# A change to a kernel

A Trainium2 kernel in raw Bass. Each change is traced through the code before it is run; then its result is given, and at the end why.

## The inputs

From the reference program:

~~~python
D_MODEL = 1024
BATCH = 1
SEQ = 512
DEPTH = 2
DEC_BATCH = 8
DEC_SEQ = 8
PAST_LEN = 4096
PAGE_SIZE = 128
N_MIXERS = 2
N_A_LAYERS = (DEPTH + 1) // 2
N_B_LAYERS = DEPTH // 2
HEAD_SIZE = 64
RWKV_HEADS = D_MODEL // HEAD_SIZE
DECAY_LORA = 64
AAA_LORA = 64
GATE_LORA = 128
GN_EPS = 6.4e-4
CONV_WIDTH = 31
LN_EPS = 1e-5
N_KEYS = 128
N_EXPERTS = N_KEYS * N_KEYS
PEER_HEADS = 8
PEER_TOPK = 16
PEER_DQ = 256
PEER_DK_HALF = PEER_DQ // 2
PEER_BLOCK = 128
RMS_EPS = 1e-6
kernel_name = "rwkv7_conformerconv_peer_hybrid_step"
_drawn_inputs = setup_inputs
def setup_inputs(seed: int = 0) -> dict:
    key = jax.random.key(seed)
    ks = iter(jax.random.split(key, 64))
    f32 = jnp.float32
    nrm = lambda shape, scale: jax.random.normal(next(ks), shape, f32) * scale
    D, A, Bn = D_MODEL, N_A_LAYERS, N_B_LAYERS
    H, N = RWKV_HEADS, HEAD_SIZE
    return {
        "x_prompt": nrm((BATCH, SEQ, D), 1.0),
        "x_sample": nrm((DEC_BATCH, DEC_SEQ, D), 1.0),
        "state_wkv": nrm((A, DEC_BATCH, H, N, N), 0.5),
        "state_shift": nrm((A, DEC_BATCH, D), 1.0),
        "state_conv": nrm((Bn, DEC_BATCH, CONV_WIDTH - 1, D), 0.5),
        "rwkv_mu": jax.random.uniform(next(ks), (A, 6, D), f32),
        "rwkv_w_rkv": nrm((A, 3, D, D), D ** -0.5),
        "rwkv_w0": nrm((A, D), 0.5) - 1.0,
        "rwkv_w1": nrm((A, D, DECAY_LORA), D ** -0.5),
        "rwkv_w2": nrm((A, DECAY_LORA, D), 0.5 * DECAY_LORA ** -0.5),
        "rwkv_a0": nrm((A, D), 0.1),
        "rwkv_a1": nrm((A, D, AAA_LORA), D ** -0.5),
        "rwkv_a2": nrm((A, AAA_LORA, D), 0.5 * AAA_LORA ** -0.5),
        "rwkv_g1": nrm((A, D, GATE_LORA), D ** -0.5),
        "rwkv_g2": nrm((A, GATE_LORA, D), GATE_LORA ** -0.5),
        "rwkv_k_k": 0.85 + nrm((A, D), 0.05),
        "rwkv_k_a": 1.0 + nrm((A, D), 0.05),
        "rwkv_r_k": nrm((A, H, N), 0.1),
        "rwkv_ln_w": 1.0 + nrm((A, D), 0.05),
        "rwkv_ln_b": nrm((A, D), 0.01),
        "rwkv_w_o": nrm((A, D, D), D ** -0.5),
        "conv_w_pw1": nrm((Bn, D, 2 * D), D ** -0.5),
        "conv_b_pw1": nrm((Bn, 2 * D), 0.01),
        "conv_w_dw": nrm((Bn, CONV_WIDTH, D), CONV_WIDTH ** -0.5),
        "conv_b_dw": nrm((Bn, D), 0.01),
        "conv_ln_g": 1.0 + nrm((Bn, D), 0.05),
        "conv_ln_b": nrm((Bn, D), 0.01),
        "conv_w_pw2": nrm((Bn, D, D), D ** -0.5),
        "conv_b_pw2": nrm((Bn, D), 0.01),
        "norm_mix": 1.0 + nrm((DEPTH, D), 0.05),
        "norm_ffn": 1.0 + nrm((DEPTH, D), 0.05),
        "peer_w_q": nrm((DEPTH, D, PEER_HEADS * PEER_DQ), D ** -0.5),
        "peer_sub_keys": nrm((DEPTH, PEER_HEADS, 2, N_KEYS, PEER_DK_HALF), PEER_DK_HALF ** -0.5),
        "peer_u": nrm((DEPTH, N_EXPERTS, D), D ** -0.5),
        "peer_v": nrm((DEPTH, N_EXPERTS, D), PEER_HEADS ** -0.5),
        "norm_final": 1.0 + nrm((D,), 0.05),
    }
def setup_inputs(seed=0):
    import zlib
    import numpy as np
    out = dict(_drawn_inputs(seed))
    spreads = {}
    factors = {'rwkv_ln_b': 2.774,
     'conv_b_pw1': 4.516,
     'conv_b_dw': 3.308,
     'conv_ln_b': 4.989,
     'conv_b_pw2': 3.636}
    for name, (base, spread) in spreads.items():
        noise = np.random.default_rng([zlib.crc32(name.encode()), seed]).standard_normal(out[name].shape)
        drawn = base * np.exp(spread * noise) if base else spread * noise
        out[name] = __import__('jax').numpy.asarray(drawn.astype(out[name].dtype))
    for name, factor in factors.items():
        out[name] = (out[name] * factor).astype(out[name].dtype)
    return out
~~~

## The kernel

This version passes the check below. Parts that the changes do not touch are left out, as marked.

~~~python
import concourse.bass as bass
from concourse import mybir
from contextlib import ExitStack
import numpy as np
F32 = mybir.dt.float32
U32 = mybir.dt.uint32
ALU = mybir.AluOpType
ACT = mybir.ActivationFunctionType
AX = mybir.AxisListType
P = 128
D = 1024
C = D // P
T = 512
SB, ST = 8, 8
NS = SB * ST
N = T + NS
HALF = N // 2
NB = T // P
HD = 64
TAPS = 31
PAST = TAPS - 1
HEADS, TOPK, NKEYS = 8, 16, 128
KAPPA = float(np.exp(-0.5))
RMS_EPS, GN_EPS, LN_EPS = 1e-6, 6.4e-4, 1e-5
LEVELS = 7
# ... lines 26 to 32 left out
class Steps:
    def __init__(self, sem, names, start=0, a_pass_ahead=False):
        self.sem, self.names, self.next = sem, list(names), 0
        self.start = len(self.names) if a_pass_ahead else start
    def value(self, name, i=0):
        return i * len(self.names) + (self.start + self.names.index(name) + 1)
    def all_before(self, i):
        return i * len(self.names) + self.start
    def before(self, name, i):
        assert self.start == len(self.names)
        return i * len(self.names) + (self.names.index(name) + 1)
    def begin(self, engine):
        assert self.start and self.next == 0
        engine.sem_inc(self.sem, self.start)
    def at(self, name):
        assert self.names[self.next] == name, (name, self.names[self.next])
        self.next = (self.next + 1) % len(self.names)
        return self.sem
class Region:
    def __init__(self, tensor, at=0):
        self.tensor, self.at = tensor, at
    def cut(self, *shape, parts=P, dtype=F32):
        n = int(np.prod(shape))
        view = self.tensor[0:parts, self.at:self.at + n]
        self.at += n
        assert self.at <= self.tensor.shape[1], (self.at, self.tensor.shape)
        if dtype != F32:
            view = view.bitcast(dtype)
        if len(shape) == 2:
            view = view.rearrange("p (a b) -> p a b", b=shape[1])
        if len(shape) == 3:
            view = view.rearrange("p (a b c) -> p a b c", b=shape[1], c=shape[2])
        return view
def halves(view):
    return view.rearrange("p (a b) -> p a b", b=HALF)
def of_banks(psum, bank, parts=slice(0, P)):
    return psum[parts, bank:bank + 2, 0:HALF]
def unsq(view, axis, n):
    return view.unsqueeze(axis).to_broadcast(list(view.shape[:axis]) + [n] + list(view.shape[axis:]))
def rmsnorm(nc, K, gain, out, store=None, ahead=()):
    n = K.name()
    act_s = Steps(K.sem(f"{n}_act"), [f"square{c}" for c in range(C)] + ["root"])
    pe_s = Steps(K.sem(f"{n}_pe"), [f"summed{c}" for c in range(C)])
    dve_s = Steps(K.sem(f"{n}_dve"), [f"scaled{c}" for c in range(C)])
# ... lines 77 to 128 left out
def time_mix_inputs(nc, K, I, h, xx, xm, hid_wa, hid_g, loaded):
# ... lines 130 to 134 left out
    dve_s = Steps(K.sem(f"{n}_dve"), mixes)
    pe_s = Steps(K.sem(f"{n}_pe"), [f"used{m}_{k}" for m in (3, 4, 5) for k in range(C)])
    tmp = [K.small[:, 0:N], K.small[:, N:2 * N]]
    with nc.Block() as block:
# ... lines 139 to 144 left out
        def _(dve):
# ... lines 146 to 154 left out
            for m in (3, 4, 5):
                for k in range(C):
                    if q >= 2:
                        dve.wait_ge(pe_s.sem, q - 1)
                    dve.scalar_tensor_tensor(out=tmp[q % 2], in0=xx[:, k, :],
                                                        scalar=K.par[:, MU0 + m, k:k + 1], in1=h[:, k, :],
                                                        op0=ALU.mult, op1=ALU.add).then_inc(dve_s.at(f"mixed{m}_{k}"), 1)
# ... lines 162 to 179 left out
        def _(act):
            act.activation(new_shift[:, :, 0:1], h[:, :, T - 1:T], ACT.Copy)
            act.activation(new_shift[:, :, 1:], h[:, :, T:N].rearrange("p c (b t) -> p c b t", t=ST)[:, :, :, ST - 1],
                           ACT.Copy)
            act.drain().then_inc(rows_ready, 1)
            act.wait_ge(pe_s.sem, pe_s.value(f"used3_{C - 1}"))
            act.activation(halves(hid_wa[0:64, :]), of_banks(K.ps, 0, slice(0, 64)), ACT.Tanh)
            act.wait_ge(pe_s.sem, pe_s.value(f"used4_{C - 1}"))
            act.activation(halves(hid_wa[64:P, :]), of_banks(K.ps, 2, slice(64, P)), ACT.Copy)
            act.wait_ge(pe_s.sem, pe_s.value(f"used5_{C - 1}"))
# ... lines 190 to 198 stand in the diff
    low2 = R.cut(2, P)
    prm, ln = R.cut(NPAR), R.cut(2, 2)
    sc, esc = R.cut(3 * NB + SB), R.cut(2, 3 * NB + SB)
    ptok = R.cut(3, NB, P)
    l_at = R.at
    L, L_low, X = R.cut(2, NB, HD), R.cut(2, NB, HD), R.cut(2, NB, HD)
    R.cut(3, P)
    x_end = R.at
    XT, XTd = R.cut(2, NB, P), R.cut(2, NB, HD)
    g_at = R.at
    G, RB, RK = (R.cut(2, NB, P) for _ in range(3))
    g_s = [f(), f()]
# ... lines 211 to 218 stand in the diff
    sy1, sy2 = Q2.cut(2, NS, parts=NS), Q2.cut(2, NS, parts=NS)
    sr_tok, su_tok = Q2.cut(P, parts=NS), Q2.cut(P, parts=NS)
    assert Q2.at <= x_end
# ... lines 222 to 232 left out
    wl = [K.sem(f"wkv_w{j}") for j in range(3)]
    low_loaded, prm_loaded, state_loaded = (K.sem(f"wkv_{x}_loaded") for x in ("low", "prm", "state"))
    p_stored, s_stored, zeroed = (K.sem(f"wkv_{x}") for x in ("p_stored", "s_stored", "zeroed"))
    def passes(front, steps):
        names = [f"{x}.0" for x in front.split()]
        for i in range(C):
            for x in steps:
                n = i + x.startswith("+") - x.startswith("-")
# ... lines 241 to 257 stand in the diff
                  + [f"gram{x}{e}" for x in ("G", "RB", "RK") for e in range(2)]
                  + [f"XT{l}_{e}" for l in range(1, LEVELS - 2) for e in range(2)] + ["-y"]
                  + [f"XT{LEVELS - 2}_{e}" for e in range(2)] + ["-s_state"] + [f"XT{LEVELS - 1}_{e}" for e in range(2)]
                  + "s_gram state0 +logs s_X1 state1 +kf s_X2 state2 s_RT state3 +kk s_y s_exp +rk yc +factors s_prod".split()))
    pool_s = Steps(K.sem("wkv_pool"), passes("", ["s_copies"]
# ... lines 263 to 276 stand in the diff
        def _(sp):
            weight = (1, 0, 2)
            def load_state(i):
                for e in range(2):
                    q = of_head(e)
# ... lines 282 to 289 left out
            for j, m in enumerate(weight):
                sp.dma_start(K.w[j], I["w_rkv"][m]).then_inc(wl[j], 16)
            sp.wait_ge(zeroed, 1)
            load_state(0)
            for i in range(C):
                if i < C - 1:
                    for j, name in enumerate(("k1", "r1", "v1")):
                        sp.wait_ge(pe_s.sem, pe_s.value(f"{name}.{i}"))
                        sp.dma_start(K.w[j], I["w_rkv"][3 * (i + 1) + weight[j]]).then_inc(wl[j], 16)
                    sp.wait_ge(act_s.sem, act_s.value(f"k1.{i}"))
# ... lines 300 to 322 left out
        def _(pe):
            def project(n, src, j, h, name):
                for k in range(C):
                    last = pe.matmul(ps[:, 2 + h, 0:HALF], K.w[j][:, k, :], src[:, k, of_half(h)], start=k == 0, stop=k == C - 1)
                    if k == C - 1:
                        last.then_inc(pe_s.at(f"{name}{h}.{n}"), 1)
                    yield
# ... lines 330 to 352 stand in the diff
                yield
                pe.wait_ge(act_s.sem, act_s.value(f"r0.{n}"))
                norm_sums(n, 0)
                yield
                pe.wait_ge(act_s.sem, act_s.value(f"n1.{n}"))
                yield from project(n, xm[0], 1, 1, "r")
                pe.wait_ge(wl[2], n * 16 + 16)
                pe.wait_ge(act_s.sem, act_s.value(f"n0.{n}"))
                yield from project(n, xm[2], 2, 0, "v")
                pe.wait_ge(act_s.sem, act_s.value(f"r1.{n}"))
# ... lines 363 to 372 left out
            def tokens(i, name, src, bank):
                for b in range(NB):
                    last = pe.transpose(ps[:, bank, b * P:(b + 1) * P], src[:, b * P:(b + 1) * P], K.ident)
                last.then_inc(pe_s.at(f"{name}.{i}"), 1)
            for _ in front(0):
                pass
            for i in range(C):
                ahead = front(i + 1) if i < C - 1 else iter(())
                def fill(count):
                    for _ in range(count):
                        next(ahead, None)
# ... lines 384 to 388 left out
                pe.wait_ge(act_s.sem, act_s.value(f"v1.{i}"))
# ... lines 390 to 397 left out
                bank = {("G", 0): 0, ("G", 1): 1, ("RB", 0): 2, ("RB", 1): 6, ("RK", 0): 3, ("RK", 1): 7}
                for name, left, right in (("G", kt, at), ("RB", bt, rt), ("RK", kt, rt)):
# ... lines 400 to 404 left out
                    if name == "RK":
                        pe.wait_ge(act_s.sem, act_s.value(f"gram_L1.{i}"))
                    for b in range(NB):
                        t = slice(b * P, (b + 1) * P)
                        for e in range(2):
                            last = pe.matmul(ps[:, bank[name, e], t], left[of_head(e), t], right[of_head(e), t], start=True, stop=True)
# ... lines 411 to 461 stand in the diff
                        pe.wait_ge(dve_s.sem, dve_s.value(f"state{b - 1}.{i}"))
                    pe.matmul(ps[:, 0, 0:P], at[:, t], sc_state[b % 2], start=True, stop=False)
                    for e in range(2):
                        q = of_head(e)
                        last = pe.matmul(ps[:, 0, q], G[:, e, b, :], ptok[:, 2, b, q], start=False, stop=e == 1)
                    last.then_inc(pe_s.at(f"R{b}.{i}"), 1)
                def rows_U(b):
                    pe.wait_ge(act_s.sem, act_s.value(f"R{b}.{i}"))
                    if b == 0:
                        pe.wait_ge(pool_s.sem, pool_s.value(f"XT_sides.{i}"))
# ... lines 472 to 495 left out
                def sample_d(l):
                    pe.wait_ge(act_s.sem, act_s.value(f"s_y{l}.{i}"))
                    for e in range(2):
                        last = pe.matmul(ps[0:NS, 4, e * NS:(e + 1) * NS], sX[:, e, :], sy1[:, e, :], start=True, stop=True)
                    for e in range(2) if l < SLEVELS - 1 else ():
# ... lines 501 to 510 stand in the diff
                last.then_inc(pe_s.at(f"s_tok.{i}"), 1)
                for j, (left, right) in enumerate(((at, bt), (bt, at), (kt, at), (bt, rt), (kt, rt))):
                    for e in range(2):
                        q = of_head(e)
                        last = pe.matmul(ps[0:NS, 5 + e, j * NS:(j + 1) * NS], left[q, T:N], right[q, T:N],
                                         start=True, stop=True)
                        if j == 4:
                            last.then_inc(pe_s.at(f"s_gram{e}.{i}"), 1)
                fill(1)
# ... lines 520 to 526 stand in the diff
                sample_d(1)
# ... lines 528 to 542 stand in the diff
                    pe.matmul(ps[:, 5 + h, :], s_factors[:, 0:2].rearrange("p a b -> p (a b)"), s_state[:, 4 * h:4 * h + 4, :], start=True, stop=True)
                for e in range(2):
# ... lines 545 to 550 stand in the diff
                fill(3)
                pe.wait_ge(dve_s.sem, dve_s.value(f"s_RT.{i}"))
                for e in range(2):
# ... lines 554 to 560 stand in the diff
                pe.matmul(ps[:, 4, 0:NS], s_rows[NS:P, :], K.ident[NS:P, NS:P], start=True, stop=False)
                for e in range(2):
                    q = of_head(e)
                    pe.matmul(ps[q, 4, 0:NS], su_tok[:, q], sRB[:, e, :], start=False, stop=False)
                    last = pe.matmul(ps[q, 4, 0:NS], stok[0:NS, 1, q], sRK[:, e, :], start=False, stop=True)
                last.then_inc(pe_s.at(f"s_Y.{i}"), 1)
                fill(4)
# ... lines 568 to 571 left out
                last.then_inc(pe_s.at(f"mean.{i}"), 1)
# ... lines 573 to 578 left out
                last.then_inc(pe_s.at(f"s_S.{i}"), 1)
# ... lines 580 to 582 left out
                last.then_inc(pe_s.at(f"var.{i}"), 1)
        @block.scalar
        def _(act):
# ... lines 586 to 589 left out
            def key(n, h):
                act.wait_ge(pe_s.sem, pe_s.value(f"k{h}.{n}"))
                act.activation(k_s[:, of_half(h)], ps[:, 2 + h, 0:HALF], ACT.Copy)
                act.activation(sq[:, of_half(h)], ps[:, 2 + h, 0:HALF], ACT.Square, scale=prm[:, K_K:K_K + 1]).then_inc(act_s.at(f"k{h}.{n}"), 1)
            def receptance(n, h):
                act.wait_ge(pe_s.sem, pe_s.value(f"r{h}.{n}"))
                act.activation(r_s[:, of_half(h)], ps[:, 2 + h, 0:HALF], ACT.Copy).then_inc(act_s.at(f"r{h}.{n}"), 1)
# ... lines 597 to 599 left out
            def value(n, h):
                act.wait_ge(pe_s.sem, pe_s.value(f"v{h}.{n}"))
                act.activation(v_s[:, of_half(h)], ps[:, 2 + h, 0:HALF], ACT.Copy).then_inc(act_s.at(f"v{h}.{n}"), 1)
            def exps(n, part):
                if part == 0:
                    act.wait_ge(dve_s.sem, dve_s.value(f"logs.{n}"))
                    act.activation(e_pos, cum, ACT.Exp, scale=-KAPPA)
                if part == 1:
                    act.activation(e_neg, cum, ACT.Exp, scale=KAPPA)
                if part == 2:
# ... lines 610 to 619 stand in the diff
            key_norm(0, 1)
            key_norm(0, 0)
# ... lines 622 to 624 left out
            for i in range(C):
                n, more = i + 1, i < C - 1
                act.wait_ge(pe_s.sem, pe_s.value(f"g.{i}"))
                act.activation(halves(g_s[i % 2]), of_banks(ps, 4), ACT.Copy).then_inc(act_s.at(f"g.{i}"), 1)
                for e, bank in enumerate((6, 7)):
                    act.wait_ge(pe_s.sem, pe_s.value(f"gram_L{e}.{i}"))
# ... lines 631 to 645 stand in the diff
                    act.wait_ge(pe_s.sem, pe_s.value(f"R{b}.{i}"))
                    act.activation(r_tok, ps[:, 0, 0:P], ACT.Copy).then_inc(act_s.at(f"R{b}.{i}"), 1)
                def rows_U(b):
                    act.wait_ge(pe_s.sem, pe_s.value(f"U{b}.{i}"))
                    act.activation(u_tok, ps[:, 0, P:2 * P], ACT.Copy).then_inc(act_s.at(f"U{b}.{i}"), 1)
                def sample_y(b):
                    act.wait_ge(pe_s.sem, pe_s.value(f"s_y{b}.{i}"))
                    last = act.activation(sy1, ps[0:NS, 7, 0:2 * NS].rearrange("p (e f) -> p e f", f=NS), ACT.Copy)
                    if b < SLEVELS - 1:
                        last = act.activation(sy2, ps[0:NS, 7, 2 * NS:4 * NS].rearrange("p (e f) -> p e f", f=NS), ACT.Copy)
# ... lines 656 to 670 stand in the diff
                if more:
                    key(n, 1)
                    exps(n, 0)
                sample_y(2)
                rows_R(2)
                if more:
                    exps(n, 1)
# ... lines 678 to 687 left out
                act.wait_ge(pe_s.sem, pe_s.value(f"s_U.{i}"))
                act.activation(su_tok, ps[0:NS, 7, 0:P], ACT.Copy).then_inc(act_s.at(f"s_U.{i}"), 1)
# ... lines 690 to 692 left out
                act.activation(y_s[:, 0:T], ps[:, 1, :], ACT.Copy).then_inc(act_s.at(f"Y.{i}"), 1)
# ... lines 694 to 697 left out
                act.wait_ge(pe_s.sem, pe_s.value(f"var.{i}"))
                act.activation(halves(sd), of_banks(ps, 0), ACT.Sqrt, bias=K.eps[:, 1:2], scale=1.0 / HD).then_inc(act_s.at(f"sd.{i}"), 1)
        @block.vector
        def _(dve):
            tt, ts, stt = dve.tensor_tensor, dve.tensor_scalar, dve.scalar_tensor_tensor
            dve.memset(s_state, 0.0).then_inc(zeroed, 1)
            dve.memset(XT, 0.0)
            def logs(n):
                dve.wait_ge(prm_loaded, n * 16 + 16)
                dve.tensor_copy(ln[:, n % 2], prm[:, LN_W:LN_W + 2])
                dve.wait_ge(act_s.sem, act_s.value(f"w1.{n}"))
                dve.tensor_tensor_scan(cum, K.reset, sg, 0.0, ALU.mult, ALU.add)
                dve.drain()
                blocks = cum[:, 0:T].rearrange("p (b t) -> p b t", t=P)
# ... lines 712 to 719 left out
                tt(lprev, cum, sg, ALU.subtract).then_inc(dve_s.at(f"logs.{n}"), 1)
            def rated_key(n):
                dve.wait_ge(act_s.sem, act_s.value(f"k1.{n}"))
                ts(kf, av, 1.0, prm[:, K_A:K_A + 1], ALU.subtract, ALU.mult)
                dve.drain()
                stt(out=kf, in0=kf, scalar=1.0, in1=k_s, op0=ALU.add, op1=ALU.mult).then_inc(dve_s.at(f"kf.{n}"), 1)
# ... lines 726 to 728 left out
            def norm_floor(n):
                dve.wait_ge(act_s.sem, act_s.value(f"n0.{n}"))
# ... lines 731 to 735 left out
            def bonus_terms(n):
                dve.wait_ge(act_s.sem, act_s.value(f"r1.{n}"))
                stt(out=rk, in0=r_s, scalar=prm[:, R_K:R_K + 1], in1=kf, op0=ALU.mult, op1=ALU.mult).then_inc(dve_s.at(f"rk.{n}"), 1)
            def make_factors(n):
                dve.wait_ge(act_s.sem, act_s.value(f"exps.{n}"))
# ... lines 741 to 747 left out
            def new_sample_state(i):
# ... lines 749 to 751 left out
                tt(s_state, s_state, unsq(esc[:, i % 2, 3 * NB:3 * NB + SB], 2, P), ALU.mult).then_inc(dve_s.at(f"s_state.{i}"), 1)
# ... lines 753 to 781 left out
            for i in range(C):
                n, more = i + 1, i < C - 1
                behind = last_norm(i - 1) if i else iter(())
                dve.wait_ge(act_s.sem, act_s.value(f"v1.{i}"))
                dve.wait_ge(pe_s.sem, pe_s.value(f"bonus.{i}"))
                tt(halves(bon[i % 2]), of_banks(ps, 2), halves(v_s), ALU.mult).then_inc(dve_s.at(f"bonus.{i}"), 1)
                for e in range(2):
                    dve.wait_ge(pe_s.sem, pe_s.value(f"gram_LT{e}.{i}"))
                    tt(XTd[:, e], by_block(ps[:, 4 + e, 0:NB * HD]), unsq(lev(0, 1), 1, NB), ALU.mult).then_inc(dve_s.at(f"maskLT{e}.{i}"), 1)
                dve.drain()
                for e in range(2):
                    tt(XTd[:, e], XTd[:, e], unsq(K.ident2, 1, NB), ALU.add).then_inc(dve_s.at(f"level0_{e}.{i}"), 1)
                banks = {("G", 0): 0, ("G", 1): 1, ("RB", 0): 2, ("RB", 1): 6, ("RK", 0): 3, ("RK", 1): 7}
                for name, dst, mask in (("G", G, K.m_before), ("RB", RB, K.m_upto), ("RK", RK, K.m_upto)):
                    for e in range(2):
                        dve.wait_ge(pe_s.sem, pe_s.value(f"gram_{name}{e}.{i}"))
                        tt(dst[:, e], by_block(ps[:, banks[name, e], :]), unsq(mask, 1, NB), ALU.mult).then_inc(dve_s.at(f"gram{name}{e}.{i}"), 1)
                if i:
# ... lines 800 to 812 stand in the diff
                def update_state(b):
                    dve.wait_ge(pe_s.sem, pe_s.value(f"S{b}.{i}"))
# ... lines 815 to 817 left out
                    last = stt(out=state, in0=state, scalar=esc[:, i % 2, NB + b:NB + b + 1], in1=s_tmp,
                               op0=ALU.mult, op1=ALU.add)
# ... lines 820 to 835 left out
                tt(scoT, sLT, unsq(lev(1, 1)[0:NS, 0:NS], 1, 2), ALU.mult).then_inc(dve_s.at(f"s_gram.{i}"), 1)
# ... lines 837 to 839 left out
                dve.wait_ge(pe_s.sem, pe_s.value(f"s_d1.{i}"))
                tt(sXT, sXT, ps[0:NS, 4, 0:2 * NS].rearrange("p (e f) -> p e f", f=NS), ALU.add)
                tt(sX, sX, ps[0:NS, 4, 2 * NS:4 * NS].rearrange("p (e f) -> p e f", f=NS), ALU.add)
                tt(sco, sL, unsq(lev(2, 0)[0:NS, 0:NS], 1, 2), ALU.mult).then_inc(dve_s.at(f"s_X1.{i}"), 1)
# ... lines 844 to 846 left out
                dve.wait_ge(pe_s.sem, pe_s.value(f"s_d2.{i}"))
                tt(sXT, sXT, ps[0:NS, 4, 0:2 * NS].rearrange("p (e f) -> p e f", f=NS), ALU.add).then_inc(dve_s.at(f"s_X2.{i}"), 1)
                update_state(2)
                dve.wait_ge(pe_s.sem, pe_s.value(f"s_RT.{i}"))
# ... lines 851 to 856 left out
                tt(sr_tok, s_rows[0:NS, :], ps[0:NS, 4, 0:P], ALU.add).then_inc(dve_s.at(f"s_RT.{i}"), 1)
# ... lines 858 to 867 left out
                dve.wait_ge(pe_s.sem, pe_s.value(f"s_Y.{i}"))
                dve.tensor_copy(y_s[:, T:N], ps[:, 4, 0:NS]).then_inc(dve_s.at(f"s_y.{i}"), 1)
                tt(uv_exp[0:NS], unsq(su_tok, 1, SB), unsq(K.seq_of[0:NS], 2, P), ALU.mult).then_inc(dve_s.at(f"s_exp.{i}"), 1)
                if more:
                    bonus_terms(n)
                dve.wait_ge(pe_s.sem, pe_s.value(f"mean.{i}"))
                stt(out=halves(yc), in0=of_banks(ps, 0), scalar=-1.0 / HD, in1=halves(y_s),
                    op0=ALU.mult, op1=ALU.add).then_inc(dve_s.at(f"yc.{i}"), 1)
                if more:
                    make_factors(n)
                dve.wait_ge(pe_s.sem, pe_s.value(f"s_S.{i}"))
# ... lines 879 to 886 left out
        def _(pool):
            for i in range(C):
                pool.wait_ge(dve_s.sem, dve_s.value(f"factors.{i}"))
                pool.tensor_copy(s_factors, factors[:, :, T:N])
# ... lines 891 to 902 stand in the diff
                last.then_inc(pool_s.at(f"XT_sides.{i}"), 1)
class Tick:
# ... lines 905 to 909 left out
def retrieval_and_conv(nc, K, I, wo_loaded, x_back):
# ... lines 911 to 913 left out
    UNITS, WIDTH, FROM = ((0, 1), (2, 3, 4)), (256, 320), (0, 256)
# ... lines 915 to 924 left out
    R = Region(K.arena)
# ... lines 926 to 933 left out
    L = Region(K.level.rearrange("p a b -> p (a b)"))
# ... lines 935 to 942 left out
    part = R.cut(2, TOPK)
# ... lines 944 to 952 left out
    root, inv, mean = (R.cut(WIDTH[1]) for _ in range(3))
# ... lines 954 to 959 left out
    wl = [K.sem(f"w_q{j}") for j in range(2)]
# ... lines 961 to 963 left out
    ask_pe, ask_act = Steps(K.sem("ask_pe"), asked), Steps(K.sem("ask_act"), asked)
# ... lines 965 to 996 left out
    pe_b, act_b, dve_b = Steps(K.sem("bg_pe"), pe_names), Steps(K.sem("bg_act"), act_names), Steps(K.sem("bg_dve"), dve_names)
    last_out = ("n0A", "n0B", "n1A", "n1B")
    ps = K.ps
    BANK = (5, 6)
    def cols(half):
# ... lines 1002 to 1021 left out
    with nc.Block() as block:
# ... lines 1023 to 1114 left out
        def _(pe):
# ... lines 1116 to 1210 left out
            def conv(n, half, t):
# ... lines 1212 to 1214 left out
                part = ps[:, 5 + half, 0:2 * P]
                def project(c, at):
                    if c:
                        pe.wait_ge(dve_b.sem, dve_b.value(f"{n}.glu{c - 1}"))
                    for j, out in enumerate((ps[:, 5, 0:w], gate)):
                        if j == half and c:
                            yield from tick.until(at + 2)
                            pe.wait_ge(act_b.sem, act_b.value(f"{n}.tap_sum{c - 1}"))
                        pe.wait_ge(bl[j], 16 * (half * 12 + C // 2 + c) + 16)
                        for k in range(C):
                            yield from tick.until(at + 2 * j + k // 4)
                            last = pe.matmul(out, wb[j][:, k, :], h[half][:, k, :], start=k == 0, stop=k == C - 1)
                    last.then_inc(pe_b.at(f"{n}.projected{c}"), 1)
# ... lines 1228 to 1310 left out
        def _(act):
# ... lines 1312 to 1389 left out
            def conv(n, half, t):
                w = WIDTH[half]
                gate_in = ps[:, 5, w:2 * w] if half == 0 else ps[:, 6, 0:w]
                part = ps[:, 5 + half, 0:2 * P]
# ... lines 1394 to 1477 left out
        def _(dve):
            tt, ts, stt = dve.tensor_tensor, dve.tensor_scalar, dve.scalar_tensor_tensor
# ... lines 1480 to 1561 left out
            def linear(n, half, at, bias=None):
                for c in range(C):
# ... lines 1564 to 1568 left out
                    add = 0.0 if bias is None else K.par[:, bias, c:c + 1]
# ... lines 1570 to 1712 left out
        self.ps = ctx.enter_context(nc.psum_tensor("psum", [P, 8, 512], F32))[:, :, :]
        cut = Region(self.cst)
# ... lines 1715 to 1718 left out
        self.ident2 = cut.cut(NS)
        self.w9 = [self.wbuf[:, j * (C + 1):(j + 1) * (C + 1), :] for j in range(3)]
        self.w = [w[:, 0:C, :] for w in self.w9]
    def sem(self, name):
        return self.ctx.enter_context(self.nc.semaphore(name))
# ... lines 1724 to 1728 left out
def build(nc, I):
    with ExitStack() as ctx:
        K = Kernel(nc, ctx)
# ... lines 1732 to 1734 left out
        K.small = K.arena[:, ARENA - 4 * N:ARENA]
# ... lines 1736 to 1738 left out
        R = Region(K.arena, work)
        xm = [R.cut(C, N) for _ in range(3)]
        hid_wa, hid_g = R.cut(N), R.cut(N)
        X = Region(K.arena, R.at)
        xx = X.cut(C, N)
        K.low, K.shift, K.new_shift = X.cut(C, 2 * P), X.cut(C, SB), X.cut(C, 1 + SB)
        low_loaded = K.sem("low1_loaded")
        rmsnorm(nc, K, NMIX0, h, ahead=[(K.low, I["low1"], low_loaded), (K.shift, I["shift"], low_loaded)])
# ... lines 1747 to 1769 left out
def kernel(**inputs):
# ... lines 1771 to 1778 left out
    rows = [*a["rwkv_mu"][0], a["rwkv_w0"][0], a["rwkv_a0"][0], a["rwkv_k_k"][0], a["rwkv_k_a"][0],
# ... lines 1780 to 1814 left out
    I = {k: nc.dram_tensor(f"in_{k}", v.shape, F32, kind="ExternalInput").ap() for k, v in arrays.items()}
# ... lines 1816 to 1820 left out
    tokens = y.transpose(2, 1, 0).reshape(N, D)
# ... lines 1822 to 1829 left out
~~~

## The check

Each version is built for the chip and then run in the instruction-level simulator with its race detector on. The run must end, and the outputs must be finite and agree with the reference within bounds. A version can fail by a data race, a semaphore race, a deadlock, NaN or inf, wrong values, a read of memory that it has not written, or a refusal by the build. The simulator fills memory that was never written with NaN and refuses most reads of bytes that still belong to an earlier tile.

## Change 1, to the kernel above

~~~diff
--- before.py
+++ after.py
@@ -190,9 +190,9 @@
             act.activation(halves(hid_g), of_banks(K.ps, 4), ACT.Sigmoid)
 def wkv(nc, K, I, xm, y_out, hid_wa, hid_g, R, wo_loaded, x_back):
     f = lambda: R.cut(N)
-    dead_at = R.at
     r_s, k_s, sg, sq, kk, cum, lprev, kf = f(), f(), f(), f(), f(), f(), f(), f()
     av, v_s, nrm = f(), f(), f()
+    dead_at = R.at
     e_pos, e_neg, e_prev, factors = f(), f(), f(), R.cut(4, N)
     at, rt, bt, kt = (factors[:, j, :] for j in range(4))
     ba, rk = lprev, sq
@@ -211,8 +211,9 @@
     bon = [None, f()]
     state, s_state = R.cut(P), R.cut(SB, P)
     Q0 = Region(K.arena, dead_at)
-    co = [[Q0.cut(NB, HD) for _ in range(2)] for _ in range(2)]
-    y1 = [Q0.cut(NB * HD) for _ in range(2)]
+    co = [[Q0.cut(2, NB // 2, HD) for _ in range(2)] for _ in range(2)]
+    y1 = [Q0.cut(2, HD * NB // 2) for _ in range(2)]
+    assert Q0.at <= dead_at + 3 * N
     Q2 = Region(K.arena, l_at)
     stok = Q2.cut(2, P)
     sL, sLT, sX, sXT, sG, sRB, sRK, sco, scoT = (Q2.cut(2, NS, parts=NS) for _ in range(9))
@@ -241,17 +242,18 @@
                 if 0 <= n < C:
                     names.append(f"{x.lstrip('+-')}.{n}")
         return names + [f"{x[1:]}.{C - 1}" for x in steps if x.startswith("-")]
-    pe_s = Steps(K.sem("wkv_pe"), passes("wa0 wa1 k0 k1 r0 n1 n0 r1 v0 v1",
+    pe_s = Steps(K.sem("wkv_pe"), passes("k0 wa0 wa1 k1 r0 n1 n0 r1 v0 v1",
                  ["g", "bonus"] + [f"gram_{x}{e}" for x in ("L", "LT", "G", "RB", "RK") for e in range(2)]
                  + [x for l in range(1, LEVELS) for x in (f"turn{l}_0", f"y{l}_0", f"turn{l}_1", f"y{l}_1",
-                                                         {1: "tok_v", 2: "tok_b", 3: "tok_k"}.get(l), f"dXT{l}_0", f"dXT{l}_1") if x]
-                 + "+wa0 R0 s_tok s_gram0 s_gram1 +wa1 U0 Y0 S0 +k0 s_y1 R1 s_d1 U1 Y1 S1 +k1".split()
-                 + "s_y2 R2 s_d2 U2 +r0 +n1 Y2 S2 +n0 s_RT R3 U3 +r1 s_U Y3 S3 +v0 s_Y mean +v1 s_S var".split()))
-    act_s = Steps(K.sem("wkv_act"), passes("w0 a0 w1 a1 k0 k1 exps r0 n1 n0 r1 v0 v1",
+                                                         {1: "tok_v", 2: "tok_b", 3: "tok_k", LEVELS - 1: "+k0"}.get(l),
+                                                         f"dXT{l}_0", f"dXT{l}_1") if x]
+                 + "R0 +wa0 s_tok s_gram0 s_gram1 +wa1 U0 Y0 S0 s_y1 R1 +k1 s_d1 U1 Y1 S1 s_y2 R2 +r0 s_d2 U2 +n1".split()
+                 + "Y2 S2 s_RT +n0 R3 U3 s_U +r1 Y3 S3 s_Y +v0 mean +v1 s_S var".split()))
+    act_s = Steps(K.sem("wkv_act"), passes("k0 w0 a0 w1 a1 k1 exps r0 n1 n0 r1 v0 v1",
                   ["g", "gram_L0", "gram_L1"]
                   + [x for l in range(1, LEVELS) for x in (f"X{l}_0", f"y{l}_0", f"X{l}_1", f"y{l}_1",
                                                           {1: "tok_v", 2: "tok_b", 3: "tok_k"}.get(l)) if x]
-                  + "+w0 +a0 R0 s_tok +w1 +a1 U0 +k0 s_y1 R1 U1 +k1 s_y2 R2 U2 +exps +r0 +n1 +n0".split()
+                  + "+k0 R0 +w0 +a0 s_tok +w1 +a1 U0 s_y1 R1 U1 +k1 s_y2 R2 U2 +exps +r0 +n1 +n0".split()
                   + "R3 U3 +r1 s_U +v0 Y +v1 ysq sd".split()))
     dve_s = Steps(K.sem("wkv_dve"), passes("logs kf kk rk factors",
                   ["bonus"] + [f"{x}{e}" for x in ("maskLT", "level0_") for e in range(2)]
@@ -263,14 +265,20 @@
                    + [f"co{l}_{e}" for l in range(1, LEVELS - 1) for e in range(2)] + ["XT_sides"]))
     assert NB == 4 and SLEVELS == 3
     ps = K.ps
+    Y_AT, D_AT = P, 2 * P
     lev = lambda l, t: K.level[:, 2 * l + t, 0:HD]
     of_head = lambda e: slice(HD * e, HD * e + HD)
     of_half = lambda h: slice(h * HALF, (h + 1) * HALF)
     block_half = lambda b, j: slice(b * P + j * HD, b * P + (j + 1) * HD)
     by_block = lambda view: view.rearrange("p (b f) -> p b f", b=NB)
+    two = lambda view: view.rearrange("p (b f) -> p b f", b=2)
     def later(view, l):
+        if len(view.shape) == 3:
+            return view.rearrange("p e (g two r) -> p e g two r", two=2, r=2 ** l)[:, :, :, 1, :]
         return view.rearrange("p (g two r) -> p g two r", two=2, r=2 ** l)[:, :, 1, :]
     def packed(view, l):
+        if len(view.shape) == 3:
+            return view.rearrange("p e (g r) -> p e g r", r=2 ** l)
         return view.rearrange("p (g r) -> p g r", r=2 ** l)
     with nc.Block() as block:
         @block.sync
@@ -330,23 +338,20 @@
             def norm_sums(n, h):
                 pe.matmul(ps[:, 2 + h, 0:HALF], K.headones, sq[:, of_half(h)], start=True, stop=True).then_inc(pe_s.at(f"n{h}.{n}"), 1)
             def front(n):
+                pe.wait_ge(wl[0], n * 16 + 16)
+                if n:
+                    pe.wait_ge(dve_s.sem, dve_s.value(f"gramRK0.{n - 1}"))
+                yield from project(n, xm[1], 0, 0, "k")
                 pe.wait_ge(low_loaded, n * 16 + 16)
                 for h in range(2):
-                    if h:
-                        pe.wait_ge(act_s.sem, act_s.value(f"a0.{n}"))
-                    elif n:
-                        pe.wait_ge(act_s.sem, act_s.value(f"tok_k.{n - 1}"))
-                        pe.wait_ge(dve_s.sem, dve_s.value(f"XT{LEVELS - 1}_0.{n - 1}"))
+                    pe.wait_ge(act_s.sem, act_s.value(f"{('k0', 'a0')[h]}.{n}"))
                     pe.matmul(ps[:, 2, 0:HALF], low2[0:HD, 0, :], hid_wa[0:HD, of_half(h)], start=True, stop=True)
                     pe.matmul(ps[:, 3, 0:HALF], low2[HD:P, 0, :], hid_wa[HD:P, of_half(h)], start=True,
                               stop=True).then_inc(pe_s.at(f"wa{h}.{n}"), 1)
                     yield
-                pe.wait_ge(wl[0], n * 16 + 16)
                 pe.wait_ge(act_s.sem, act_s.value(f"a1.{n}"))
-                for h in range(2):
-                    yield from project(n, xm[1], 0, h, "k")
+                yield from project(n, xm[1], 0, 1, "k")
                 pe.wait_ge(wl[1], n * 16 + 16)
-                pe.wait_ge(act_s.sem, act_s.value(f"k0.{n}"))
                 yield from project(n, xm[0], 1, 0, "r")
                 pe.wait_ge(act_s.sem, act_s.value(f"k1.{n}"))
                 norm_sums(n, 1)
@@ -411,51 +416,49 @@
                             if b == NB - 1:
                                 last.then_inc(pe_s.at(f"gram_{name}{e}.{i}"), 1)
                 for l in range(1, LEVELS):
-                    for e in range(2):
+                    corner = l == LEVELS - 1
+                    for g in range(2):
                         if l > 1:
-                            pe.wait_ge(dve_s.sem, dve_s.value(f"XT{l - 1}_{e}.{i}"))
-                        elif e == 0:
+                            pe.wait_ge(dve_s.sem, dve_s.value(f"XT{l - 1}_{g}.{i}"))
+                        elif g == 0:
                             pe.wait_ge(dve_s.sem, dve_s.value(f"gramG1.{i}"))
-                        for b in range(NB):
-                            for j in range(2 if l < LEVELS - 1 else 1):
-                                last = pe.matmul(ps[of_head(j), 4 * e + 1, b * HD:(b + 1) * HD], XTd[of_head(j), e, b, :],
-                                                 K.ident2[of_head(j)], start=True, stop=True)
-                        last.then_inc(pe_s.at(f"turn{l}_{e}.{i}"), 1)
-                        if l < LEVELS - 1:
-                            pe.wait_ge(pool_s.sem, pool_s.value(f"co{l}_{e}.{i}"))
-                        for b in range(NB):
-                            if l < LEVELS - 1:
-                                for j in range(2):
-                                    out = ps[of_head(j), 4 * e, b * HD // 2:(b + 1) * HD // 2]
-                                    last = pe.matmul(packed(out, l), co[l % 2][e][of_head(j), b, :], later(XTd[of_head(j), e, b, :], l),
+                        for b in range(2):
+                            for e in range(2):
+                                for j in range(1 if corner else 2):
+                                    last = pe.matmul(ps[of_head(j ^ e), 4 * g + e, b * HD:(b + 1) * HD], XTd[of_head(j), e, 2 * g + b, :],
+                                                     K.ident2[of_head(j)], start=True, stop=True)
+                        last.then_inc(pe_s.at(f"turn{l}_{g}.{i}"), 1)
+                        if not corner:
+                            pe.wait_ge(pool_s.sem, pool_s.value(f"co{l}_{g}.{i}"))
+                        for b in range(2):
+                            for e in range(2):
+                                for j in range(0 if corner else 2):
+                                    out = ps[of_head(j ^ e), 4 * g + e, Y_AT + b * HD // 2:Y_AT + (b + 1) * HD // 2]
+                                    last = pe.matmul(packed(out, l), co[l % 2][g][of_head(j), e, b, :], later(XTd[of_head(j), e, 2 * g + b, :], l),
                                                      start=True, stop=True)
-                            else:
-                                last = pe.matmul(ps[0:HD, 4 * e, b * HD:(b + 1) * HD], L_low[HD:P, e, b, :], XTd[HD:P, e, b, :],
-                                                 start=True, stop=True)
-                        last.then_inc(pe_s.at(f"y{l}_{e}.{i}"), 1)
+                                if corner:
+                                    last = pe.matmul(ps[of_head(e), 4 * g + e, Y_AT + b * HD:Y_AT + (b + 1) * HD], L_low[HD:P, e, 2 * g + b, :],
+                                                     XTd[HD:P, e, 2 * g + b, :], start=True, stop=True)
+                        last.then_inc(pe_s.at(f"y{l}_{g}.{i}"), 1)
                     if l == 1:
-                        pe.wait_ge(dve_s.sem, dve_s.value(f"gramRK0.{i}"))
-                        tokens(i, "tok_v", v_s, 3)
+                        pe.wait_ge(dve_s.sem, dve_s.value(f"gramRB1.{i}"))
+                        tokens(i, "tok_v", v_s, 6)
                     if l == 2:
                         pe.wait_ge(dve_s.sem, dve_s.value(f"gramRK1.{i}"))
                         tokens(i, "tok_b", bt, 7)
                     if l == 3:
                         pe.wait_ge(act_s.sem, act_s.value(f"tok_v.{i}"))
-                        tokens(i, "tok_k", kt, 3)
-                    for e in range(2):
-                        pe.wait_ge(act_s.sem, act_s.value(f"y{l}_{e}.{i}"))
-                        if l == 1:
-                            pe.wait_ge(dve_s.sem, dve_s.value(f"gramRB{e}.{i}"))
-                        for b in range(NB):
-                            if l < LEVELS - 1:
-                                for j in range(2):
-                                    t = slice(b * HD // 2, (b + 1) * HD // 2)
-                                    last = pe.matmul(ps[of_head(j), 4 * e + 2, t], X[of_head(j), e, b, :], y1[e][of_head(j), t],
-                                                     start=True, stop=True)
-                            else:
-                                t = slice(b * HD, (b + 1) * HD)
-                                last = pe.matmul(ps[0:HD, 4 * e + 2, t], X[0:HD, e, b, :], y1[e][0:HD, t], start=True, stop=True)
-                        last.then_inc(pe_s.at(f"dXT{l}_{e}.{i}"), 1)
+                        tokens(i, "tok_k", kt, 6)
+                    fill((0, 0, 1, 1, 2, 2, 2)[l])
+                    for g in range(2):
+                        pe.wait_ge(act_s.sem, act_s.value(f"y{l}_{g}.{i}"))
+                        for b in range(2):
+                            for e in range(2):
+                                for j in range(1 if corner else 2):
+                                    q, width = of_head(j ^ e), HD if corner else HD // 2
+                                    last = pe.matmul(ps[of_head(j), 4 * g + e, D_AT + b * width:D_AT + (b + 1) * width], X[q, e, 2 * g + b, :],
+                                                     y1[g][q, e, b * width:(b + 1) * width], start=True, stop=True)
+                        last.then_inc(pe_s.at(f"dXT{l}_{g}.{i}"), 1)
                 def rows_R(b):
                     t = slice(b * P, (b + 1) * P)
                     if b:
@@ -501,10 +504,10 @@
                         last = pe.matmul(ps[0:NS, 4, (2 + e) * NS:(3 + e) * NS], sXT[:, e, :], sy2[:, e, :],
                                          start=True, stop=True)
                     last.then_inc(pe_s.at(f"s_d{l}.{i}"), 1)
-                fill(1)
                 pe.wait_ge(act_s.sem, act_s.value(f"tok_k.{i}"))
                 pe.wait_ge(dve_s.sem, dve_s.value(f"XT{LEVELS - 1}_1.{i}"))
                 rows_R(0)
+                fill(1)
                 pe.wait_ge(pool_s.sem, pool_s.value(f"s_copies.{i}"))
                 for j, src in enumerate((s_factors[:, 2:4], s_vv)):
                     last = pe.transpose(ps[:, 4, j * P:(j + 1) * P], src.rearrange("p a b -> p (a b)"), K.ident)
@@ -520,7 +523,7 @@
                 rows_U(0)
                 fill(2)
                 rows_Y_S(0)
-                fill(6)
+                fill(3)
                 sample_y(1)
                 rows_R(1)
                 fill(3)
@@ -528,15 +531,14 @@
                 rows_U(1)
                 fill(3)
                 rows_Y_S(1)
-                fill(5)
+                fill(3)
                 sample_y(2)
                 rows_R(2)
-                fill(3)
+                fill(2)
                 sample_d(2)
                 rows_U(2)
-                fill(3)
+                fill(1)
                 rows_Y_S(2)
-                fill(4)
                 pe.wait_ge(state_loaded, i * 32 + 32)
                 pe.wait_ge(dve_s.sem, dve_s.value(f"s_X2.{i}"))
                 for h in range(2):
@@ -545,6 +547,7 @@
                     q = of_head(e)
                     last = pe.matmul(ps[0:NS, 4, q], sG[:, e, :], stok[0:NS, 1, q], start=True, stop=True)
                 last.then_inc(pe_s.at(f"s_RT.{i}"), 1)
+                fill(1)
                 rows_R(3)
                 fill(3)
                 rows_U(3)
@@ -554,7 +557,7 @@
                     q = of_head(e)
                     last = pe.matmul(ps[0:NS, 7, q], sXT[:, e, :], sr_tok[:, q], start=True, stop=True)
                 last.then_inc(pe_s.at(f"s_U.{i}"), 1)
-                fill(3)
+                fill(2)
                 rows_Y_S(3)
                 fill(4)
                 pe.wait_ge(act_s.sem, act_s.value(f"s_U.{i}"))
@@ -610,10 +613,10 @@
                     act.activation(e_prev, lprev, ACT.Exp, scale=-KAPPA)
                     act.activation(esc[:, n % 2], sc, ACT.Exp, scale=-KAPPA).then_inc(act_s.at(f"exps.{n}"), 1)
             act.wait_ge(prm_loaded, 16)
+            key(0, 0)
             for h in range(2):
                 decay_and_rate(0, h)
-            for h in range(2):
-                key(0, h)
+            key(0, 1)
             for part in range(3):
                 exps(0, part)
             receptance(0, 0)
@@ -631,15 +634,23 @@
                     act.activation(L[:, e], by_block(ps[:, bank, 0:NB * HD]), ACT.Copy)
                     act.activation(L_low[HD:P, e], by_block(ps[HD:P, bank, NB * HD:2 * NB * HD]), ACT.Copy).then_inc(act_s.at(f"gram_L{e}.{i}"), 1)
                 for l in range(1, LEVELS):
-                    part = slice(0, P if l < LEVELS - 1 else HD)
-                    for e in range(2):
-                        act.wait_ge(pe_s.sem, pe_s.value(f"turn{l}_{e}.{i}"))
-                        act.activation(X[part, e], by_block(ps[part, 4 * e + 1, 0:NB * HD]), ACT.Copy).then_inc(act_s.at(f"X{l}_{e}.{i}"), 1)
-                        act.wait_ge(pe_s.sem, pe_s.value(f"y{l}_{e}.{i}"))
-                        cols = slice(0, NB * HD // 2 if l < LEVELS - 1 else NB * HD)
-                        act.activation(y1[e][part, cols], ps[part, 4 * e, cols], ACT.Copy).then_inc(act_s.at(f"y{l}_{e}.{i}"), 1)
+                    corner, width = l == LEVELS - 1, HD if l == LEVELS - 1 else HD // 2
+                    for g in range(2):
+                        blocks = slice(2 * g, 2 * g + 2)
+                        act.wait_ge(pe_s.sem, pe_s.value(f"turn{l}_{g}.{i}"))
+                        for e in range(2) if corner else ():
+                            last = act.activation(X[of_head(e), e, blocks], two(ps[of_head(e), 4 * g + e, 0:P]), ACT.Copy)
+                        if not corner:
+                            last = act.activation(X[:, :, blocks], ps[:, 4 * g:4 * g + 2, 0:P].rearrange("p e (b f) -> p e b f", b=2), ACT.Copy)
+                        last.then_inc(act_s.at(f"X{l}_{g}.{i}"), 1)
+                        act.wait_ge(pe_s.sem, pe_s.value(f"y{l}_{g}.{i}"))
+                        for e in range(2) if corner else ():
+                            last = act.activation(y1[g][of_head(e), e, 0:P], ps[of_head(e), 4 * g + e, Y_AT:Y_AT + P], ACT.Copy)
+                        if not corner:
+                            last = act.activation(y1[g][:, :, 0:HD], ps[:, 4 * g:4 * g + 2, Y_AT:Y_AT + HD], ACT.Copy)
+                        last.then_inc(act_s.at(f"y{l}_{g}.{i}"), 1)
                     if l <= 3:
-                        j, bank, name = ((2, 3, "tok_v"), (0, 7, "tok_b"), (1, 3, "tok_k"))[l - 1]
+                        j, bank, name = ((2, 6, "tok_v"), (0, 7, "tok_b"), (1, 6, "tok_k"))[l - 1]
                         act.wait_ge(pe_s.sem, pe_s.value(f"{name}.{i}"))
                         act.activation(ptok[:, j], by_block(ps[:, bank, :]), ACT.Copy).then_inc(act_s.at(f"{name}.{i}"), 1)
                 def rows_R(b):
@@ -656,15 +667,15 @@
                     last.then_inc(act_s.at(f"s_y{b}.{i}"), 1)
                 if more:
                     act.wait_ge(prm_loaded, n * 16 + 16)
+                    key(n, 0)
+                rows_R(0)
+                if more:
                     decay_and_rate(n, 0)
-                rows_R(0)
                 act.wait_ge(pe_s.sem, pe_s.value(f"s_tok.{i}"))
                 act.activation(stok, ps[:, 4, 0:2 * P].rearrange("p (j f) -> p j f", f=P), ACT.Copy).then_inc(act_s.at(f"s_tok.{i}"), 1)
                 if more:
                     decay_and_rate(n, 1)
                 rows_U(0)
-                if more:
-                    key(n, 0)
                 sample_y(1)
                 rows_R(1)
                 rows_U(1)
@@ -800,13 +811,14 @@
                     dve.wait_ge(p_stored, i * 32)
                 dve.memset(state, 0.0)
                 for l in range(1, LEVELS):
-                    for e in range(2):
-                        dve.wait_ge(pe_s.sem, pe_s.value(f"dXT{l}_{e}.{i}"))
+                    for g in range(2):
+                        dve.wait_ge(pe_s.sem, pe_s.value(f"dXT{l}_{g}.{i}"))
                         if l < LEVELS - 1:
-                            rows = later(XTd[:, e].rearrange("p b f -> p (b f)"), l)
-                            tt(rows, rows, packed(ps[:, 4 * e + 2, 0:T // 4], l), ALU.add).then_inc(dve_s.at(f"XT{l}_{e}.{i}"), 1)
+                            rows = later(XTd[:, :, 2 * g:2 * g + 2].rearrange("p e b f -> p e (b f)"), l)
+                            tt(rows, rows, packed(ps[:, 4 * g:4 * g + 2, D_AT:D_AT + HD], l), ALU.add).then_inc(dve_s.at(f"XT{l}_{g}.{i}"), 1)
                         else:
-                            dve.tensor_copy(XT[0:HD, e, :, HD:P], by_block(ps[0:HD, 4 * e + 2, 0:NB * HD])).then_inc(dve_s.at(f"XT{l}_{e}.{i}"), 1)
+                            dve.tensor_copy(XT[0:HD, :, 2 * g:2 * g + 2, HD:P], ps[0:HD, 4 * g:4 * g + 2, D_AT:D_AT + P].rearrange(
+                                "p e (b f) -> p e b f", b=2)).then_inc(dve_s.at(f"XT{l}_{g}.{i}"), 1)
                     if l < LEVELS - 1:
                         next(behind, None)
                         next(behind, None)
@@ -891,12 +903,13 @@
                 pool.wait_ge(act_s.sem, act_s.value(f"v1.{i}"))
                 pool.tensor_copy(s_vv, unsq(v_s[:, T:N], 1, 2)).then_inc(pool_s.at(f"s_copies.{i}"), 1)
                 for l in range(1, LEVELS - 1):
-                    for e in range(2):
+                    for g in range(2):
                         if l == 1:
-                            pool.wait_ge(act_s.sem, act_s.value(f"gram_L{e}.{i}"))
+                            pool.wait_ge(act_s.sem, act_s.value(f"gram_L1.{i}"))
                         if l > 2:
-                            pool.wait_ge(pe_s.sem, pe_s.value(f"y{l - 2}_{e}.{i}"))
-                        pool.tensor_tensor(co[l % 2][e], L[:, e], unsq(lev(l, 0), 1, NB), ALU.mult).then_inc(pool_s.at(f"co{l}_{e}.{i}"), 1)
+                            pool.wait_ge(pe_s.sem, pe_s.value(f"y{l - 2}_{g}.{i}"))
+                        pool.tensor_tensor(co[l % 2][g], L[:, :, 2 * g:2 * g + 2], unsq(unsq(lev(l, 0), 1, 2), 1, 2),
+                                           ALU.mult).then_inc(pool_s.at(f"co{l}_{g}.{i}"), 1)
                 pool.wait_ge(dve_s.sem, dve_s.value(f"XT{LEVELS - 2}_1.{i}"))
                 for j in range(2):
                     last = pool.tensor_copy(XT[of_head(j), :, :, of_head(j)], XTd[of_head(j)])
~~~

### Trace

**Step 1. Hunks in order.**
- `dead_at` moves past eleven N-wide fields. `co` and `y1` now lie on `e_pos, e_neg, e_prev`, regrouped by block pair, with an assert.
- Step lists: `k0` leads `front` and lands in level 6. ACT's `k0` precedes `R0`.
- `Y_AT, D_AT = 128, 256`; `two`, `later` and `packed` take 3-D views.
- `front` reordered: `wl[0]` and `gramRK0` waits, k0 into bank 2, wa0/wa1, k1.
- PE levels: turn, y and dXT all use banks `4 * g + e`; tok_v and tok_k use bank 6; a `fill` is added per level.
- Later PE `fill` counts change.
- ACT: prologue order, X and y1 copies by pair, banks 0,1 or 4,5, `key(n, 0)` before `rows_R(0)`.
- DVE: XT update by pair. Pool: `co` by pair.

**Step 2. Does Q0 fit and is its memory dead?** `co` takes 4 x 2*2*64 = 1024 floats and `y1` takes 2 x 256 = 512, giving 1536. The limit is 3N = 1728. Pool writes `co` only after `factors.{i}`, the last front step of DVE, whose `make_factors` follows `exps`. For the next pass, `exps(n, 0)` overwrites the region on ACT after ACT has waited for `R0.{i}`, which PE issues after `dXT6_1.{i}`. PE matmuls complete in program order, so every `co` and `y1` read has ended.

**Step 3. May `k0` of the next pass write `k_s` and `sq` this early?** `rk` is `sq`, read by the bonus matmul. ACT's key waits for `k0.{n}`, which PE completes after `bonus.{i}`. In the old layout `co` and `y1` overwrote these fields in the levels, so they had to be dead already. Moving `dead_at` keeps later level writes off the new key. No conflict appears.

**Step 4. Fill counts.** Levels 1 to 6 give 0+1+1+2+2+2 = 8 yields, exactly the eight of `project(..., 0, "k")`; k0's increment falls after `y6_1` and before `dXT6_0`, as listed. Next come wa0 (after R0) and wa1 (the unchanged fill after s_gram). k1 has 2+3+3 = 8, ending after R1. r0 has 3+3+2 = 8, ending after R2. Then n1 follows U2 and n0 follows s_RT. r1 has 3+3+2 = 8, then v0 4+4. These agree with the list.

**Step 5. Bank 2 and the removed waits.** k0 starts at level 2 after `gramRK0.{n - 1}`. DVE reads RB0 (bank 2) before RK0 (bank 3), and the bonus earlier still. The old dXT use of bank 2 is gone. wa0 waits for `k0`, so ACT's read of bank 2 has ended. k1 goes to bank 3 behind `a1`. The dropped `act k0` wait before r0 is covered, because `a1` comes later than `k0` in ACT's list. The waits on `tok_k` and `XT6_0` guarded banks 3 and 2 as level scratch; tokens now use 6 and 7.

**Step 6. `wl[0]` inside the levels.** At pass i, level 2, PE waits for `(i + 1) * 16 + 16`. SP issues that load in its iteration i, after `k1.{i}`. Could the end of SP iteration i-1 wait for `s_state.{i - 1}`? DVE gives that step in pass i only after `XT5_1`, which would close a cycle. Those SP lines are left out, so this stays an open risk and not a finding.

**Step 7. Crossed halves, values.** turn writes `of_head(j ^ e)` from rows j, y uses the same output half, and dXT reads `X[q]` and `y1[g][q]` at q = `of_head(j ^ e)` and returns to `of_head(j)`. For e=1, j=0: turned to 64..127, multiplied there, returned to 0..63, where XTd block j=0 lives. In the corner, X and y1 are copied only at `of_head(e)`, and dXT reads only that. No unwritten bytes are read.

**Step 8. Shapes and engines.** ACT reads `ps[:, 4g:4g+2, 0:P]` as partition plus [2,2,64], within 4-D. The DVE `later` view is partition plus e, g, r. Pool touches only SBUF. `co[l % 2][g]` is rewritten after `y{l - 2}_{g}`, and co1 of both pairs waits for `gram_L1`, since each pair spans both heads.

**Step 9. Tokens.** tok_v goes to bank 6 after `gramRB1`; tok_b to bank 7 after `gramRK1`; tok_k to bank 6 after ACT's `tok_v`. All three are guarded by bank.

**Step 10. Sharing inside a level: does anything keep ACT and PE apart?** Take l=2, g=0. PE writes turn to banks 0 and 1, columns 0..127, and increments `turn2_0`. ACT waits for exactly that and runs `act.activation(X[:, :, blocks], ps[:, 4 * g:4 * g + 2, 0:P]...)`, reading both banks on all 128 partitions. PE's next wait is `pe.wait_ge(pool_s.sem, pool_s.value(f"co{l}_{g}.{i}"))`, which concerns Pool alone. It then writes y to `ps[of_head(j ^ e), 4 * g + e, Y_AT + ...]`: the same banks 0 and 1, columns 128..191, both halves. PE waits on nothing from `X2_0` before this. Previously turn was in bank `4 * e + 1` and y in `4 * e`, so the same schedule used distinct banks. The bytes are disjoint now, yet the Trainium skill's PSUM page states that a TensorE write and a ScalarE read in one bank and quadrant at once raise `PSUM_COLLISION`, at disjoint columns too, and that the reader mostly gets wrong data.

**Step 11. Is some indirect order present?** Pool's co2 depends on `gram_L1` through its queue and co3 on `y1_{g}`; neither follows X of the same level. For l=6 the co wait is absent, so y6 directly follows turn6. The pattern recurs at g=1 in banks 4 and 5 and at every level. The other accesses are closed: dXT waits for ACT's `y{l}_{g}`, which follows X, and the next turn waits for `XT{l}_{g}`.

**Step 12. Row tiles.** In the corner, turn uses rows 0..63 and y uses rows 64..127 into the same bank and half `of_head(e)`, with no wait. The skill names two row tiles in one bank and quadrant as a collision as well. This is a second, later hazard of the same kind.

**Step 13. Weighing.** The arithmetic, counts and memory reuse hold. The unordered ACT read of turn against PE's y write in one bank starts in level 1 of pass 0, and is met first. The hidden SP order could cause a hang only from pass 1. The doubt is whether the detector judges PSUM by bank or by bytes; by bytes this would go through. The forecast is a PSUM bank conflict.

Verdict before the run: it fails with a data race (chance of passing: 36 in 100).

### Result

The version failed with a data race.

~~~text
PsumBankConflict: PSUM bank conflict (core 0): Activation READ(psum) and the earlier PE WRITE(psum) both use PSUM bank 0, partitions 0-31, and nothing orders them: the earlier instruction is PE instruction #199 and engine Activation is only synchronized with PE instructions through #194.
Prior Instruction I-667 :  PE Matmult out=[dt.float32@psum_set+160:[[4096, 64], [1, 32]]] in=[dt.float32@arena_set+34873:[[41450, 64], [4, 16], [1, 2]], dt.float32@arena_set+26496:[[41450, 64], [1, 64]]] start_tensor_calc=True stop_tensor_calc=True tile_size=(64, 64) tile_position=(0, 0) 
Current Instruction I-5126 : ACT Activation wait:S[wkv_pe]>=23 out=[dt.float32@arena_set+32887:[[41450, 128], [256, 2], [1, 128]]] in=[dt.float32@psum_set:[[4096, 128], [512, 2], [1, 128]], 0, 1, 0] func=ActivationFunctionType.Copy  update:S[wkv_act]++1
~~~

## Trying a fix

Step 10 found this: ACT's level-1 X copy reads bank 0 while PE #199, a y matmul at column 160, writes it; ACT is synchronized only through #194. PE must wait for X{l}_{g} before y; this wait also closes step 12, and spare banks hold tokens and k0.

~~~diff
--- before.py
+++ after.py
@@ -429,4 +429,5 @@
                                                      K.ident2[of_head(j)], start=True, stop=True)
                         last.then_inc(pe_s.at(f"turn{l}_{g}.{i}"), 1)
+                        pe.wait_ge(act_s.sem, act_s.value(f"X{l}_{g}.{i}"))
                         if not corner:
                             pe.wait_ge(pool_s.sem, pool_s.value(f"co{l}_{g}.{i}"))
~~~

The turn matmuls are now finished and read before y enters their banks, in both groups and in the corner. ACT's X waits for turn, and the waits ahead of it on ACT are for steps that come before that turn, so the wait adds no cycle. The risk is step 6: PE needs the next key weights at level 2, and the left-out SP lines may hold that load behind s_state, which comes after XT5_1. A deadlock from pass 1 would then show. Chance of passing: 62 in 100.

The patched version passed the check.

The patch cures the fault: PE now writes y after ACT has read turn, and the run ended without the cycle that the forecast guessed at in left-out SP lines. It was not run on a chip. It gives up the overlap of the X copy with y. "must wait" is too strong: holding ACT's X copy until y's increment would order that pair too. "spare banks hold tokens and k0" omits bank 3, idle between `gramRK0` and `wa0`.

## Why change 1 failed

The deciding rule is on the skill's PSUM page: two engines may not use one bank and quadrant unordered, even at disjoint columns. Before the change turn lay in bank `4 * e + 1` and y in `4 * e`, so ACT's copy needed no order against y.

A chip is exposed too. Nothing arbitrates the bank, and overlapping accesses raise `PSUM_COLLISION`, mostly with wrong data for the reader. This version was not run on a chip.

The trace in hindsight. The forecast was right. Step 10 decided it, and step 13 placed it correctly in level 1 of pass 0.

Step 1 is false in that `two` takes a 3-D view: it splits a 2-D view, and only `later` and `packed` gain a 3-D case.

Step 3 is false in "In the old layout `co` and `y1` overwrote these fields". They took 1536 floats from `r_s`, covering `r_s`, `k_s` and part of `sg`; `sq` began at 3 x 576 = 1728. The step's bonus order still covers `sq`.

Step 6 rested on left-out SP lines; the patched version keeps the early `wl[0]` wait and ends, so no such cycle stopped it. Step 13's doubt is settled: the detector judges by bank.

Step 12's row-tile clash was not reported, so no run shows whether the check would have caught it. The patched version lacks it: corner y now waits for ACT's `X{l}_{g}`, which follows the end of turn.

To carry over. When a change lets two engines use one PSUM bank in the same 32-partition quadrant, check that their accesses are ordered, one way or the other, even at disjoint columns. Check also that PE writes from different row tiles of one tiling mode into one bank and quadrant have a wait or an explicit drain between them.
